# Moving the two fast-unit weight sums (T1 and T3) of both feed-forward up-projections from the Pool engine to the Vector engine

A Trainium2 kernel in raw Bass, reviewed for correctness before it was run.

## The reference

~~~python
import math
import jax, jax.numpy as jnp
from jax import lax
import numpy as np
D_MODEL = 1024
BATCH = 1
SEQ = 512
DEPTH = 1
CHUNK = 64
Q_BLOCK = 128
D_FF = 2816
EPS = 1e-6
GLA_HEADS = 4
GLA_DK = 48
GLA_DV = 96
GLA_RANK = 16
GLA_GATE_NORM = 16.0
DIFF_HEADS = 4
DIFF_DQK = 48
DIFF_DV = 96
CONV_DIM = 256
CONV_WIDTH = 3
NUM_BUCKETS = 32
MAX_DISTANCE = 128
GLA_WIDTH = GLA_HEADS * GLA_DV
DIFF_WIDTH = DIFF_HEADS * DIFF_DV
MIX_WIDTH = GLA_WIDTH + DIFF_WIDTH + CONV_DIM
IN_SPLITS = (GLA_HEADS * GLA_DK, GLA_HEADS * GLA_DK, GLA_WIDTH, GLA_RANK, GLA_WIDTH,
             DIFF_HEADS * 2 * DIFF_DQK, DIFF_HEADS * 2 * DIFF_DQK, DIFF_WIDTH,
             CONV_DIM, CONV_DIM, CONV_DIM)
N_IN = 3088
kernel_name = "hybrid_gla_diffattn_shortconv_macaron"
def rms_norm(x, g):
    xf = x.astype(jnp.float32)
    y = xf * lax.rsqrt(jnp.mean(xf * xf, axis=-1, keepdims=True) + EPS)
    return (y * g.astype(jnp.float32)).astype(x.dtype)
def swiglu(h, w_gate, w_up, w_down):
    return (jax.nn.silu(h @ w_gate) * (h @ w_up)) @ w_down
def t5_bucket(rel):
    nb = NUM_BUCKETS // 2
    max_exact = nb // 2
    ret = (rel > 0).astype(jnp.int32) * nb
    n = jnp.abs(rel)
    nf = jnp.maximum(n, 1).astype(jnp.float32)
    large = max_exact + (jnp.log(nf / max_exact) / math.log(MAX_DISTANCE / max_exact)
                         * (nb - max_exact)).astype(jnp.int32)
    large = jnp.minimum(large, nb - 1)
    return ret + jnp.where(n < max_exact, n, large)
def gla_chunked(q, k, v, g):
    Bsz, S, H, dk = q.shape
    dv = v.shape[-1]
    nc = S // CHUNK
    def to_chunks(t):
        return t.astype(jnp.float32).reshape(Bsz, nc, CHUNK, H, t.shape[-1]).transpose(1, 0, 3, 2, 4)
    qc = to_chunks(q) * (dk ** -0.5)
    kc, vc = to_chunks(k), to_chunks(v)
    bc = jnp.cumsum(to_chunks(g), axis=3)
    causal = jnp.tril(jnp.ones((CHUNK, CHUNK), bool))[:, :, None]
    def step(state, inp):
        qi, ki, vi, bi = inp
        diff = bi[:, :, :, None, :] - bi[:, :, None, :, :]
        decay = jnp.where(causal, jnp.exp(jnp.where(causal, diff, 0.0)), 0.0)
        scores = jnp.einsum('bhtk,bhtsk,bhsk->bhts', qi, decay, ki)
        b_last = bi[:, :, -1:, :]
        o = scores @ vi + jnp.einsum('bhtk,bhkv->bhtv', qi * jnp.exp(bi), state)
        state = (state * jnp.exp(b_last)[:, :, 0, :, None]
                 + jnp.einsum('bhsk,bhsv->bhkv', ki * jnp.exp(b_last - bi), vi))
        return state, o
    state0 = jnp.zeros((Bsz, H, dk, dv), jnp.float32)
    _, o = lax.scan(step, state0, (qc, kc, vc, bc))
    return o.transpose(1, 0, 3, 2, 4).reshape(Bsz, S, H, dv)
def diff_attention(q1, q2, k1, k2, v, lam, rel_bias):
    Bsz, H, S, d = q1.shape
    nq = S // Q_BLOCK
    scale = d ** -0.5
    kpos = jnp.arange(S)
    bias_table = rel_bias.astype(jnp.float32)
    def to_blocks(t):
        return t.reshape(Bsz, H, nq, Q_BLOCK, d).transpose(2, 0, 1, 3, 4)
    def one_block(args):
        i, q1b, q2b = args
        qpos = i * Q_BLOCK + jnp.arange(Q_BLOCK)
        bias = bias_table[t5_bucket(kpos[None, :] - qpos[:, None])].transpose(2, 0, 1)
        allowed = (kpos[None, :] // CHUNK) <= (qpos[:, None] // CHUNK)
        def attn_map(qb, kk):
            s = jnp.einsum('bhqd,bhkd->bhqk', qb, kk) * scale + bias
            return jax.nn.softmax(jnp.where(allowed, s, -jnp.inf), axis=-1)
        p = attn_map(q1b, k1) - lam * attn_map(q2b, k2)
        return jnp.einsum('bhqk,bhkv->bhqv', p, v)
    o = lax.map(one_block, (jnp.arange(nq), to_blocks(q1), to_blocks(q2)))
    return o.transpose(1, 2, 0, 3, 4).reshape(Bsz, H, S, v.shape[-1])
def short_conv(b_gate, c_gate, u, w):
    z = (c_gate * u).astype(jnp.float32)
    y = lax.conv_general_dilated(z, w.astype(jnp.float32)[:, None, :], window_strides=(1,),
                                 padding=[(CONV_WIDTH - 1, 0)],
                                 dimension_numbers=('NWC', 'WIO', 'NWC'),
                                 feature_group_count=CONV_DIM)
    return b_gate.astype(jnp.float32) * y
def hybrid_mixer(h, w_in, gk_up, gk_bias, gla_norm, lq1, lk1, lq2, lk2, diff_subln,
                 rel_bias, conv_w, w_out, lam_init):
    Bsz, S, _ = h.shape
    offsets = [int(o) for o in np.cumsum(IN_SPLITS)[:-1]]
    p = h @ w_in
    (gq, gk, gv, g_lr, g_gate, dq, dk, dv, cb, cc, ch) = jnp.split(p, offsets, axis=-1)
    g = jax.nn.log_sigmoid((g_lr @ gk_up + gk_bias).astype(jnp.float32)) / GLA_GATE_NORM
    o = gla_chunked(gq.reshape(Bsz, S, GLA_HEADS, GLA_DK), gk.reshape(Bsz, S, GLA_HEADS, GLA_DK),
                    gv.reshape(Bsz, S, GLA_HEADS, GLA_DV), g.reshape(Bsz, S, GLA_HEADS, GLA_DK))
    gla_out = (rms_norm(o, gla_norm)
               * jax.nn.silu(g_gate.astype(jnp.float32).reshape(Bsz, S, GLA_HEADS, GLA_DV))
               ).reshape(Bsz, S, GLA_WIDTH)
    def heads(t, d):
        return t.astype(jnp.float32).reshape(Bsz, S, DIFF_HEADS, d).transpose(0, 2, 1, 3)
    q = heads(dq, 2 * DIFF_DQK)
    k = heads(dk, 2 * DIFF_DQK)
    v = heads(dv, DIFF_DV)
    f32 = jnp.float32
    lam = (jnp.exp(jnp.sum(lq1.astype(f32) * lk1.astype(f32)))
           - jnp.exp(jnp.sum(lq2.astype(f32) * lk2.astype(f32))) + lam_init)
    o = diff_attention(q[..., :DIFF_DQK], q[..., DIFF_DQK:], k[..., :DIFF_DQK], k[..., DIFF_DQK:],
                       v, lam, rel_bias)
    diff_out = (rms_norm(o, diff_subln) * (1.0 - lam_init)).transpose(0, 2, 1, 3).reshape(Bsz, S, DIFF_WIDTH)
    conv_out = short_conv(cb, cc, ch, conv_w)
    mixed = jnp.concatenate([gla_out, diff_out, conv_out], axis=-1).astype(h.dtype)
    return mixed @ w_out
def setup_inputs(seed: int = 0) -> dict:
    key = jax.random.key(seed)
    ks = jax.random.split(key, 32)
    f32 = jnp.float32
    def nrm(i, shape, scale):
        return jax.random.normal(ks[i], shape, f32) * scale
    def gain(i, shape):
        return 1.0 + 0.02 * jax.random.normal(ks[i], shape, f32)
    L = DEPTH
    return {
        "x": nrm(0, (BATCH, SEQ, D_MODEL), 1.0),
        "ffn1_norm": gain(1, (L, D_MODEL)),
        "ffn1_gate": nrm(2, (L, D_MODEL, D_FF), D_MODEL ** -0.5),
        "ffn1_up": nrm(3, (L, D_MODEL, D_FF), D_MODEL ** -0.5),
        "ffn1_down": nrm(4, (L, D_FF, D_MODEL), D_FF ** -0.5),
        "mix_norm": gain(5, (L, D_MODEL)),
        "w_in": nrm(6, (L, D_MODEL, N_IN), D_MODEL ** -0.5),
        "gla_gk_up": nrm(7, (L, GLA_RANK, GLA_HEADS * GLA_DK), GLA_RANK ** -0.5),
        "gla_gk_bias": nrm(8, (L, GLA_HEADS * GLA_DK), 0.1),
        "gla_norm": gain(9, (L, GLA_DV)),
        "diff_lambda_q1": nrm(10, (L, DIFF_DQK), 0.1),
        "diff_lambda_k1": nrm(11, (L, DIFF_DQK), 0.1),
        "diff_lambda_q2": nrm(12, (L, DIFF_DQK), 0.1),
        "diff_lambda_k2": nrm(13, (L, DIFF_DQK), 0.1),
        "diff_subln": gain(14, (L, DIFF_DV)),
        "rel_bias": nrm(15, (NUM_BUCKETS, DIFF_HEADS), 0.5),
        "conv_w": nrm(16, (L, CONV_WIDTH, CONV_DIM), CONV_WIDTH ** -0.5),
        "w_out": nrm(17, (L, MIX_WIDTH, D_MODEL), MIX_WIDTH ** -0.5),
        "ffn2_norm": gain(18, (L, D_MODEL)),
        "ffn2_gate": nrm(19, (L, D_MODEL, D_FF), D_MODEL ** -0.5),
        "ffn2_up": nrm(20, (L, D_MODEL, D_FF), D_MODEL ** -0.5),
        "ffn2_down": nrm(21, (L, D_FF, D_MODEL), D_FF ** -0.5),
        "final_norm": gain(22, (D_MODEL,)),
    }
def reference(x, ffn1_norm, ffn1_gate, ffn1_up, ffn1_down, mix_norm, w_in, gla_gk_up,
              gla_gk_bias, gla_norm, diff_lambda_q1, diff_lambda_k1, diff_lambda_q2,
              diff_lambda_k2, diff_subln, rel_bias, conv_w, w_out, ffn2_norm, ffn2_gate,
              ffn2_up, ffn2_down, final_norm):
    for l in range(DEPTH):
        lam_init = 0.8 - 0.6 * math.exp(-0.3 * l)
        x = x + 0.5 * swiglu(rms_norm(x, ffn1_norm[l]), ffn1_gate[l], ffn1_up[l], ffn1_down[l])
        x = x + hybrid_mixer(rms_norm(x, mix_norm[l]), w_in[l], gla_gk_up[l], gla_gk_bias[l],
                             gla_norm[l], diff_lambda_q1[l], diff_lambda_k1[l], diff_lambda_q2[l],
                             diff_lambda_k2[l], diff_subln[l], rel_bias, conv_w[l], w_out[l],
                             lam_init).astype(x.dtype)
        x = x + 0.5 * swiglu(rms_norm(x, ffn2_norm[l]), ffn2_gate[l], ffn2_up[l], ffn2_down[l])
    return rms_norm(x, final_norm)
_drawn_inputs = setup_inputs
def setup_inputs(seed=0):
    import zlib
    import numpy as np
    out = dict(_drawn_inputs(seed))
    spreads = {}
    factors = {'ffn1_norm': 4.591,
     'gla_gk_bias': 4.232,
     'gla_norm': 8.0,
     'diff_subln': 7.666,
     'ffn2_norm': 8.0,
     'final_norm': 2.822}
    for name, (base, spread) in spreads.items():
        noise = np.random.default_rng([zlib.crc32(name.encode()), seed]).standard_normal(out[name].shape)
        drawn = base * np.exp(spread * noise) if base else spread * noise
        out[name] = __import__('jax').numpy.asarray(drawn.astype(out[name].dtype))
    for name, factor in factors.items():
        out[name] = (out[name] * factor).astype(out[name].dtype)
    return out
~~~

## The kernel before

This version passed the check below.

Parts that the change does not touch are left out, as marked.

~~~python
import math
from contextlib import ExitStack
import numpy as np
import concourse.bass as bass
from concourse import mybir
F32 = mybir.dt.float32
F32R = mybir.dt.float32r
U32 = mybir.dt.uint32
ACT = mybir.ActivationFunctionType
ALU = mybir.AluOpType
AX_X = mybir.AxisListType.X
P = 128
D = 1024
S = 512
FF = 2816
KT = D // P
FT = FF // P
NB = S // P
EPS = 1e-6
LAM_INIT = 0.8 - 0.6 * math.exp(0.0)
DK, DV, RANK = 48, 96, 16
HEADS = 4
COPIES = P // HEADS
CHUNK = 64
NCHUNK = S // CHUNK
GW = HEADS * DV
NEG = -1e30
UPW = KT * P
NATW = 3 * GW
SLOTW = max(UPW, NATW)
WARM_UP = 24
HALF = S // 2
HK = KT // 2
HW = HK * P
PLAIN = 4
FAST = FT - PLAIN
T1, T2, T3, T4, U2 = range(5)
GA, GB, GC = slice(T1, T3), slice(T3, T4), slice(T4, U2 + 1)
S1, S2, S3, S4 = range(4)
PAIR_SLABS = 6
DOWN_SLABS = PAIR_SLABS * KT // 2
DOWN_BANKS = [(6, 2), (4, 5)]
PIECES = 4
PIECEW = UPW // PIECES
NAT_DV, NAT_GV, NAT_GATE = range(3)
NAT_PARTS = [(0, 3), (3, 3), (6, 2)]
T_DQK, T_GQ, T_GK, T_CONV = 0, 8, 10, 12
N_T = 18
MIX = ([("N", NAT_DV, k, n) for k, n in NAT_PARTS] + [("T", t) for t in range(T_CONV)]
       + [("N", NAT_GV, k, n) for k, n in NAT_PARTS] + [("N", NAT_GATE, k, n) for k, n in NAT_PARTS]
       + [("T", t) for t in range(T_CONV, N_T)])
NMIX = len(MIX)
UP1 = 0
DN1 = UP1 + 2 * PLAIN + FAST
MX = DN1 + DOWN_SLABS
WO = MX + NMIX
UP2 = WO + KT
DN2 = UP2 + 2 * PLAIN + FAST
END = DN2 + DOWN_SLABS
def hook(j, half):
    return 2 * j + half
H_ATT = hook(5, 0)
UNITS = HEADS * NB
H_Z = hook(13, 0)
H_X = [hook(14, 1), hook(18, 0)]
H_L = [hook(17, 0), hook(20, 1)]
H_ONORM = hook(15, 0)
H_OTR = hook(16, 1)
H_U = hook(22, 0)
H_O = hook(24, 0)
H_GTR = hook(25, 1)
LEVELS = [32, 16, 8, 4, 2, 1]
L_DIAG, L_CUM, L_SUF = 6, 6, 7
L_ORDER = [L_DIAG] + list(range(6))
L_SPLIT = 4
FINAL_ON_DVE = [True, False, True, False, True, False, True, True]
HALF_BANK = [0, 1]
LAST_STAT = [7, 6]
LAST_MEAN, LAST_SPREAD = 4, 12
# ... lines 80 to 98 left out
def build_layer(nc, xT, up_w, down_w, t_w, nat_w, out_w, gains, gk_up, gk_bias, gla_gain, diff_gain,
                lam_qk, rel_bias, conv_w, onehot, decay_mats, level_masks, ident_c, out):
    tvec = nc.dram_tensor("bias_by_distance", (HEADS * COPIES, 5 * P), F32, kind="Internal")
    with ExitStack() as ctx:
        def sb(name, shape, dt=F32, stack=ctx):
            return stack.enter_context(nc.sbuf_tensor(name, shape, dt))
        def sem(name):
            return ctx.enter_context(nc.semaphore(name))
# ... lines 107 to 141 left out
        small = sb("small", [P, 160])
        with ExitStack() as st:
            dbias = sb("dbias", [P, HEADS, S], stack=st)
            dqk = sb("dqk", [P, 2, 2, S], stack=st)
# ... lines 146 to 156 left out
        x = sb("x", [P, KT, S])
        raw = sb("raw", [P, 2, SLOTW])
        rinv = sb("rinv", [P, S])
        sq_sum = sb("sq_sum", [P, S])
# ... lines 161 to 185 left out
        ps = ctx.enter_context(nc.psum_tensor("ps", [P, 8, S], F32))
        ps8 = ps[:, 4:6, :].rearrange("p a (m t) -> p (a m) t", t=P)
        STAT = 7
# ... lines 189 to 193 left out
        A_BANK, B_BANK, C_BANK = (0, 1), (2, 3), (4, 5)
        first_slabs = [(first_raw[:], first_hi[:], first_lo[:]), (raw[:, 1, :], w_hi[:, 1, :], w_lo[:, 1, :])]
        x_loaded = [sem(f"x_loaded{k}") for k in range(KT)]
        start_loaded = sem("start_loaded")
        mix_loaded, masks_loaded = sem("mix_loaded"), sem("masks_loaded")
        bias_stored = sem("bias_stored")
        bias_loaded = sem("bias_loaded")
        raw_loaded = [sem("raw_loaded0"), sem("raw_loaded1")]
        piece_loaded = [sem(f"piece_loaded{q}") for q in range(PIECES)]
        piece_hi, piece_lo = sem("piece_hi"), sem("piece_lo")
# ... lines 204 to 217 left out
        snap_ready = [sem(f"snap{i}_ready") for i in range(3)]
        u_loaded = [sem("u_loaded0"), sem("u_loaded1")]
        ga_hi, gb_hi, gc_hi = sem("ga_hi"), sem("gb_hi"), sem("gc_hi")
        ga_lo, gb_lo, gc_lo = sem("ga_lo"), sem("gb_lo"), sem("gc_lo")
        t1_ready, t2_ready, t3_ready, t4_ready = (sem(f"t{i}_ready") for i in (1, 2, 3, 4))
        c11_added, c11_scaled, c21_scaled = sem("c11_added"), sem("c11_scaled"), sem("c21_scaled")
        c12_done, c22_done = sem("c12_done"), sem("c22_done")
# ... lines 225 to 244 left out
        def level_bank(n):
            return 6 - 2 * (n % 7 // 2 % 2), n % 7 % 2 * NB * CHUNK
        def slot(s):
            return s % 2
        def loads(s):
            return 16 * (s // 2)
        @block.sync
        def _(sp):
            def load(s, src, n=0):
                if not (isinstance(n, int) and s + n < 3):
                    sp.wait_ge(lo_ready, n + (s - 1))
                w = slab_width(s)
                sp.dma_start(raw[:, slot(s), 0:w], src[:, 0:w]).then_inc(raw_loaded[slot(s)], 16)
            def load_unit(f, up0, b, i):
                v = 2 * i + b
                s = up0 + 2 * PLAIN + b
                load(s, up_w[f, v + PLAIN, 0], 2 * i)
                if isinstance(i, int) and i == 0:
                    sp.wait_ge(slab_used, up0 + 2)
                else:
                    sp.wait_ge(gc_lo, v + (FAST * f - 1))
                sp.dma_start(raw_u[:, b, :], up_w[f, v + PLAIN, 1]).then_inc(u_loaded[b], 16)
            def load_ffn(f, up0, dn0):
                for m in range(2 if up0 == 0 else 0, PLAIN):
                    for half in range(2):
                        load(up0 + 2 * m + half, up_w[f, m, half])
                for b in range(2):
                    load_unit(f, up0, b, 0)
                with sp.Fori(1, FAST // 2) as i:
                    for b in range(2):
                        load_unit(f, up0, b, i)
                for d in range(DOWN_SLABS):
                    if d < 2:
# ... lines 278 to 285 left out
            load(3, up_w[0, 1, 1])
            load_ffn(0, UP1, DN1)
            for j, kind in enumerate(MIX):
                if kind[0] == "T":
# ... lines 290 to 292 left out
                if j == 1:
                    sp.wait_ge(bias_stored, 16)
            with sp.Fori(0, KT // 2) as i:
                for half in range(2):
                    load(WO + half, out_w[2 * i + half], 2 * i)
            load_ffn(1, UP2, DN2)
            for c in range(2):
                for k in range(0, KT, 2):
                    on_dve, all_dve = sum(FINAL_ON_DVE[:k + 2]), sum(FINAL_ON_DVE)
                    sp.wait_ge(final_ready, c * all_dve + on_dve)
                    sp.wait_ge(pool_final, min(c * (KT - all_dve) + k + 2 - on_dve, 2 * (KT - all_dve)))
                    sp.dma_start(out[k:k + 2, :, half_tokens(c)].rearrange("k p s -> p k s"),
                                 x[:, k:k + 2, half_tokens(c)]).then_inc(out_stored, 16)
            sp.wait_ge(out_stored, 16 * KT)
        @block.gpsimd
        def _(pool):
            def square_tile(phase, k):
                n = KT * phase
                if isinstance(k, int) and k == 0:
                    pool.wait_ge(stat_ready, 2 * phase)
                    pool.tensor_tensor(sq_sum[:], x[:, 0, :], x[:, 0, :], ALU.mult).then_inc(sq_added, 1)
                    return
                pool.wait_ge(sq_added, n + k)
                tile_sq = lz[:, 0, :] if phase == 2 else sq[:]
                pool.tensor_tensor(tile_sq, x[:, k, :], x[:, k, :], ALU.mult).then_inc(squared, 1)
                pool.wait_ge(squared, (n - phase - (KT - 1)) + k)
                pool.tensor_tensor(sq_sum[:], sq_sum[:], tile_sq, ALU.add).then_inc(sq_added, 1)
            def square_phase(phase):
                pool.wait_ge(x_updated, KT * (phase - 1) + 1)
                square_tile(phase, 0)
                with pool.Fori(1, KT) as k:
                    pool.wait_ge(x_updated, k + (KT * (phase - 1) + 1))
                    square_tile(phase, k)
            pool.memset(ones[:], 1.0 / D).then_inc(consts_set, 1)
            pool.memset(eps_t[:], EPS).then_inc(consts_set, 1)
            pool.memset(one_t[:], 1.0).then_inc(consts_set, 1)
            def sums(f, up0, b, i):
                v = 2 * i + b
                s = up0 + 2 * PLAIN + b
                pool.wait_ge(raw_loaded[slot(s)], 16 * i + loads(s))
                pool.wait_ge(u_loaded[b], 16 * i + 16 * (FAST // 2 * f + 1))
                if not (isinstance(i, int) and v + f == 0):
                    pool.wait_ge(ga_lo, v + FAST * f)
                pool.tensor_tensor(t_raw[:, T1, :], raw[:, slot(s), 0:HW], raw_u[:, b, 0:HW], ALU.add)\
                    .then_inc(t1_ready, 1)
                if not (isinstance(i, int) and v + f == 0):
                    pool.wait_ge(gb_lo, v + FAST * f)
                pool.tensor_tensor(t_raw[:, T3, :], raw_u[:, b, 0:HW], raw_u[:, b, HW:UPW], ALU.add)\
                    .then_inc(t3_ready, 1)
            def unit_sums(f, up0):
                for b in range(2):
                    sums(f, up0, b, 0)
                with pool.Fori(1, FAST // 2) as i:
                    for b in range(2):
                        sums(f, up0, b, i)
            unit_sums(0, UP1)
            pool.wait_ge(start_dve, 2)
            pool.dma_start(tvec.ap(), tv_s).then_inc(bias_stored, 16)
            square_phase(1)
            pool.wait_ge(bias_stored, 16)
            pool.wait_ge(slab_used, MX)
            pool.wait_ge(x_updated, KT)
            for h in range(HEADS):
                for g in range(HEADS):
                    rows = bass.AP(tvec, h * COPIES * 5 * P + P - 1 - g * COPIES, [[5 * P - 1, COPIES], [1, S]])
                    pool.dma_start(dbias[g * COPIES:(g + 1) * COPIES, h, :], rows).then_inc(bias_loaded, 16)
            for dst, src in ((dmat_in, decay_mats), (bias_row, gk_bias), (gkup, gk_up)):
                pool.dma_start(dst, src).then_inc(mix_loaded, 16)
            pool.wait_ge(pv_done, UNITS)
            pool.dma_start(masks[:], level_masks).then_inc(masks_loaded, 16)
            for p in range(2):
                pool.wait_ge(decay_ready, NB * (p + 1))
                pool.wait_ge(tile_copied, T_GK + 2)
                for lv, hs in enumerate(LEVELS):
                    e, g = (a.rearrange("p (n two h) -> p n two h", two=2, h=hs)[:, :, 1, :]
                            for a in (e_dec[:, lv, :], gqk[:, p, :]))
                    pool.tensor_tensor(e, e, g, ALU.mult).then_inc(products_q_ready, 1)
            square_phase(2)
            unit_sums(1, UP2)
            for c in range(2):
                t = half_tokens(c)
                pool.wait_ge(rinv_ready, 4 + c)
                pool.wait_ge(xgain_ready, KT - 1)
                for k in range(KT):
                    if not FINAL_ON_DVE[k]:
                        pool.tensor_tensor(x[:, k, t], x[:, k, t], rinv[:, t], ALU.mult).then_inc(pool_final, 1)
        @block.tensor
        def _(pe):
            def wait_slab(s, n=0):
                pe.wait_ge(lo_ready, n + (s + 1))
            def three(out_ap, a, b, first, last, resumed=False):
                pe.matmul(out_ap, a[0], b[0], start=first, stop=False, skip_group_check=resumed)
                pe.matmul(out_ap, a[0], b[1], start=False, stop=False, skip_group_check=resumed)
                return pe.matmul(out_ap, a[1], b[0], start=False, stop=last, skip_group_check=resumed)
            def part(s, lo, hi):
                return w_hi[:, slot(s), lo:hi], w_lo[:, slot(s), lo:hi]
            def start_lambda():
                pe.wait_ge(rinv_ready, 1)
                pe.wait_ge(start_dve, 1)
                pe.matmul(ps[:, 7, 0:2], ones[0:DK, :], lamprod[:], start=True, stop=True).then_inc(start_mm, 1)
            def start_bias():
                pe.wait_ge(start_loaded, 16 * 7)
                pe.wait_ge(start_act, 1)
                for lo, hi in ((0, S), (S, 5 * P)):
                    last = pe.matmul(ps[:, 6 + lo // S, 0:hi - lo], relb[:], onehot_s[:, lo:hi],
                                     start=True, stop=True)
                last.then_inc(bias_mm, 1)
            def mean_squares(phase):
                pe.wait_ge(sq_added, KT * (phase + 1))
                for b in range(NB):
                    last = pe.matmul(ps[:, STAT, b:b + 1], sq_sum[:, b * P:(b + 1) * P], ones[:, 0:1],
                                     start=True, stop=True)
# ... lines 405 to 426 left out
            def product(s, bank, first_use, n=0, spread_at=None):
                wait_slab(s, n)
                for k in range(KT):
                    if k == spread_at:
                        spread_rms(0)
                    if first_use is not None:
                        pe.wait_ge(xg_lo_ready, first_use + k + 1)
                    last = three(ps[:, bank, :], part(s, k * P, (k + 1) * P), (xg_hi[:, k, :], xg_lo[:, k, :]),
                                 k == 0, k == KT - 1)
                return last
            def ffn_up(f, up0):
                phase = 2 * f
                def pair(m):
                    b = m % 2
                    first = m == 0
                    if m + f >= 2:
                        pe.wait_ge(gate_scaled, PLAIN * f + m - 1)
                        pe.wait_ge(h_ready, FT * f + m - 1)
                    g = up0 + 2 * m
                    last = product(g, b, KT * phase if first else None)
                    last.then_inc(slab_used, 1)
# ... lines 448 to 454 left out
                def blocks(bank, moving, hi, lo, first):
                    for j in range(HK):
                        c = slice(j * P, (j + 1) * P)
                        end = three(ps[:, bank, 0:HALF], (hi[:, c], lo[:, c]), moving[j],
                                    first and j == 0, j == HK - 1, not first)
                    return end
                def x_block(k0, t):
# ... lines 462 to 464 left out
                def m1_m2(i, b):
                    v = 2 * i + b
                    s = up0 + 2 * PLAIN + b
                    g_hi, g_lo = w_hi[:, slot(s), :], w_lo[:, slot(s), :]
                    if isinstance(i, int) and i == 0:
                        pe.wait_ge(gate_scaled, PLAIN * f + PLAIN - 1 + b)
                    else:
                        pe.wait_ge(c21_scaled, v + (FAST * f - 1))
                    wait_slab(s, 2 * i)
                    blocks(A_BANK[b], x_block(0, 0), g_hi[:, 0:HW], g_lo[:, 0:HW], True).then_inc(m1_done, 1)
                    if not (isinstance(i, int) and i == 0):
                        pe.wait_ge(c11_added, v + (FAST * f - 1))
                    blocks(C_BANK[b], x_block(HK, 0), g_hi[:, HW:UPW], g_lo[:, HW:UPW], True)\
                        .then_inc(slab_used, 1)
                def m4_m3(i, b):
# ... lines 480 to 487 left out
                def m6_m5_m7(i, b):
                    v = 2 * i + b
                    if isinstance(i, int) and v == 0:
                        pe.wait_ge(s_lo_ready, HK * (f + 1))
                    pe.wait_ge(ga_lo, v + (FAST * f + 1))
                    pe.wait_ge(snap_ready[0], v + (FAST * f + 1))
                    blocks(A_BANK[b], s_block(S2), sum_hi[:, T2, :], sum_lo[:, T2, :], False)\
                        .then_inc(m6_done, 1)
                    if isinstance(i, int) and i == 0:
                        pe.wait_ge(h_ready, FT * f + PLAIN - 1 + b)
                    else:
                        pe.wait_ge(c12_done, v + (FAST * f - 1))
                    blocks(B_BANK[b], s_block(S1), sum_hi[:, T1, :], sum_lo[:, T1, :], True)\
                        .then_inc(m5_done, 1)
                    pe.wait_ge(gb_lo, v + (FAST * f + 1))
                    pe.wait_ge(snap_ready[1], v + (FAST * f + 1))
                    blocks(A_BANK[b], s_block(S3), sum_hi[:, T3, :], sum_lo[:, T3, :], False)\
                        .then_inc(m7_done, 1)
                if f == 0:
                    first_pair()
                else:
                    pair(0)
                for m in range(1, PLAIN):
                    pair(m)
                    if f == 0 and m == 2:
# ... lines 513 to 518 left out
                if f == 0:
                    start_bias()
                with pe.Fori(1, FAST // 2) as i:
                    m1_m2(i, 0)
                    m4_m3(i - 1, 1)
# ... lines 524 to 803 left out
        def _(act):
# ... lines 805 to 808 left out
            def split_hi(s, n=0):
                if isinstance(s, int) and s >= END:
                    return
                if not (isinstance(n, int) and s + n < 3):
                    act.wait_ge(slab_used, n + (min(s, END - 2) - 1))
                act.wait_ge(raw_loaded[slot(s)], 8 * n + loads(s))
                w = slab_width(s)
                dst = w_hi[:, slot(s), 0:w]
                if isinstance(s, int) and isinstance(n, int) and s >= END - 3:
                    k = KT * (s - (END - 3))
                    dst = last_hi[:, k:k + w // P, :].rearrange("p k c -> p (k c)")
                act.activation(dst, raw[:, slot(s), 0:w], ACT.Copy).then_inc(hi_ready, 1)
            def operand_hi(phase, k, gi):
                act.activation(xg_hi[:, k, :], x[:, k, :], ACT.Copy, scale=gain[:, gi, bass.ds(k, 1)])\
# ... lines 823 to 847 left out
            def copy_rms(phase):
                act.wait_ge(stat_ready, 2 * phase + 2)
                act.activation(rinv[:], ps[:, STAT, :], ACT.Copy).then_inc(rinv_ready, 1)
            def ffn_up(f, up0):
                gi = 2 * f
                def pair(m):
# ... lines 854 to 856 left out
                    if m == 0:
# ... lines 858 to 862 left out
                        copy_rms(2 * f)
                    act.wait_ge(gate_scaled, PLAIN * f + m + 1)
                    act.activation(gate_s[:, m % 2, :], gate_s[:, m % 2, :], ACT.Silu).then_inc(silu_done, 1)
                    if m and m < PLAIN - 1:
# ... lines 867 to 878 left out
                def ga(i, b):
                    v = 2 * i + b
                    act.wait_ge(t2_ready, v + (FAST * f + 1))
                    if not (isinstance(i, int) and v + f == 0):
                        act.wait_ge(m5_done, v + FAST * f)
                    act.activation(sum_hi[:, GA, :], t_raw[:, GA, :], ACT.Copy).then_inc(ga_hi, 1)
                def gb(i, b):
                    v = 2 * i + b
                    act.wait_ge(t3_ready, v + (FAST * f + 1))
                    if not (isinstance(i, int) and v + f == 0):
                        act.wait_ge(m7_done, v + FAST * f)
                    act.activation(sum_hi[:, GB, :], t_raw[:, GB, :], ACT.Copy).then_inc(gb_hi, 1)
                def take(q, i, b, bank, done, used):
                    v = 2 * i + b
# ... lines 893 to 935 left out
            def split_h(f, kk):
                if kk == 0:
                    act.wait_ge(gc_lo, FAST * (f + 1) - 1)
                if kk == 2:
                    act.wait_ge(ga_lo, FAST * (f + 1))
                if kk == 4:
                    act.wait_ge(gc_lo, FAST * (f + 1))
# ... lines 943 to 1107 left out
            def out_tile(i, b):
                m = 2 * i + b
                if isinstance(i, int) and m >= KT - 2:
                    split_hi(WO + m + 2)
                else:
# ... lines 1113 to 1116 left out
            for b in range(2):
                out_tile(0, b)
            with act.Fori(1, KT // 2 - 1) as i:
                for b in range(2):
                    out_tile(i, b)
            for b in range(2):
                out_tile(KT // 2 - 1, b)
            ffn_up(1, UP2)
            ffn_down(1, DN2, None)
        @block.vector
        def _(dve):
# ... lines 1128 to 1132 left out
            def split_lo(s, n=0):
                if isinstance(s, int) and s >= END:
                    return
                dve.wait_ge(hi_ready, n + (s + 1))
                w = slab_width(s)
                lo, hi = w_lo[:, slot(s), 0:w], w_hi[:, slot(s), 0:w]
                if isinstance(s, int) and isinstance(n, int) and s >= END - 3:
                    k = KT * (s - (END - 3))
                    lo, hi = (t[:, k:k + w // P, :].rearrange("p k c -> p (k c)") for t in (last_lo, last_hi))
                dve.tensor_tensor(lo, raw[:, slot(s), 0:w], hi, ALU.subtract).then_inc(lo_ready, 1)
            def operand_lo(phase, k, gi):
                dve.wait_ge(xg_hi_ready, KT * phase + k + 1)
                dve.scalar_tensor_tensor(xg_lo[:, k, :], x[:, k, :], gain[:, gi, bass.ds(k, 1)], xg_hi[:, k, :],
                                         ALU.mult, ALU.subtract).then_inc(xg_lo_ready, 1)
            def final_sum(k):
                dve.wait_ge(final_squared, k + 1)
                if isinstance(k, int) and k == 0:
                    dve.wait_ge(stat_ready, 6)
                    dve.tensor_copy(sq_sum[:], sq[:]).then_inc(sq_added, 1)
                else:
                    dve.wait_ge(sq_added, 3 * KT + k)
                    dve.tensor_tensor(sq_sum[:], sq_sum[:], sq[:], ALU.add).then_inc(sq_added, 1)
            def invert(phase):
                dve.wait_ge(rms_ready, phase + 1)
                result(dve.reciprocal(rnat[:], rnat[:]))
                for b in range(NB):
                    last = dve.tensor_scalar(rinv[:, b * P:(b + 1) * P], ident[:], rnat[:, b:b + 1], float(D),
                                             ALU.mult, ALU.mult)
                last.then_inc(diag_ready, 1)
            def ffn_up(f, up0):
                gi = 2 * f
                def s_operands():
                    for j in range(HK):
                        dve.wait_ge(a1_ready, HK * f + j + 1)
                        dve.scalar_tensor_tensor(s_raw[:, j, S1, :], x[:, HK + j, HALF:S], gain[:, gi, HK + j:HK + j + 1],
                                                 a1[:, j, HALF:S], ALU.mult, ALU.subtract).then_inc(s_diff, 1)
                    dve.tensor_tensor(s_raw[:, :, S3, :], a1[:, :, 0:HALF], a1[:, :, HALF:S], ALU.subtract)
                    dve.wait_ge(s_diff, (HK + 1) * f + HK)
                    dve.scalar_tensor_tensor(s_raw[:, :, S2, :], s_raw[:, :, S1, :], -1.0, a1[:, :, 0:HALF],
                                             ALU.mult, ALU.subtract).then_inc(s_diff, 1)
                    dve.wait_ge(s_diff, (HK + 1) * (f + 1))
                    for j in range(HK):
                        dve.scalar_tensor_tensor(s_raw[:, j, S4, :], x[:, HK + j, 0:HALF],
                                                 neg_gain[:, gi, HK + j:HK + j + 1], s_raw[:, j, S2, :],
                                                 ALU.mult, ALU.subtract).then_inc(s_made, 1)
                def pair(m):
                    b = m % 2
                    s = up0 + 2 * m
                    if m == 0:
                        split_lo(s + (2 if f else 3))
                        invert(2 * f)
                        if f:
                            split_lo(s + 3)
                        dve.wait_ge(rinv_ready, 2 * f + 1)
                    dve.wait_ge(slab_used, s + 1)
                    dve.tensor_tensor(gate_s[:, b, :], ps[:, b, :], rinv[:], ALU.mult).then_inc(gate_scaled, 1)
                    if m == PLAIN - 1:
                        t2(0, 0)
                        t4(0, 0)
                    if m:
                        split_lo(s + 2)
                    if m == PLAIN - 1:
                        ga(0, 0)
                        gb(0, 0)
                    dve.wait_ge(slab_used, s + 2)
                    dve.wait_ge(silu_done, FT * f + m + 1)
                    dve.tensor_tensor(h[:, m, :], gate_s[:, b, :], ps[:, 2 + b, :], ALU.mult).then_inc(h_ready, 1)
                    if m and m < PLAIN - 1:
                        split_lo(s + 3)
                    if m == 1:
                        s_operands()
                    if m == 2:
                        for j in range(HK):
                            dve.wait_ge(s_hi_ready, HK * f + j + 1)
                            dve.tensor_tensor(s_lo[:, j, :, :], s_raw[:, j, :, :], s_hi[:, j, :, :], ALU.subtract)\
                                .then_inc(s_lo_ready, 1)
                def t2(i, b):
                    v = 2 * i + b
                    dve.wait_ge(t1_ready, v + (FAST * f + 1))
                    dve.tensor_tensor(t_raw[:, T2, :], t_raw[:, T1, :], raw_u[:, b, HW:UPW], ALU.add)\
                        .then_inc(t2_ready, 1)
                def t4(i, b):
                    v = 2 * i + b
                    dve.wait_ge(t3_ready, v + (FAST * f + 1))
                    dve.wait_ge(t2_ready, v + (FAST * f + 1))
                    dve.tensor_tensor(raw_u[:, b, 0:HW], t_raw[:, T2, :], raw[:, slot(up0 + 2 * PLAIN + b), HW:UPW],
                                      ALU.add).then_inc(t4_ready, 1)
                def ga(i, b):
                    dve.wait_ge(ga_hi, 2 * i + b + (FAST * f + 1))
                    dve.tensor_tensor(sum_lo[:, GA, :], t_raw[:, GA, :], sum_hi[:, GA, :], ALU.subtract)\
                        .then_inc(ga_lo, 1)
                def gb(i, b):
                    dve.wait_ge(gb_hi, 2 * i + b + (FAST * f + 1))
                    dve.tensor_tensor(sum_lo[:, GB, :], t_raw[:, GB, :], sum_hi[:, GB, :], ALU.subtract)\
                        .then_inc(gb_lo, 1)
                def gc(i, b):
                    dve.wait_ge(gc_hi, 2 * i + b + (FAST * f + 1))
                    dve.tensor_tensor(sum_lo[:, GC, :], raw_u[:, b, :].rearrange("p (a c) -> p a c", a=2),
                                      sum_hi[:, GC, :], ALU.subtract).then_inc(gc_lo, 1)
                def c22(i, b):
                    v = 2 * i + b
                    dve.wait_ge(snap_ready[2], v + (FAST * f + 1))
                    dve.scalar_tensor_tensor(h[:, PLAIN + v, HALF:S], ps[:, B_BANK[b], 0:HALF], -1.0, snap[:, 2, :],
                                             ALU.mult, ALU.subtract).then_inc(c22_done, 1)
                def c21(i, b):
                    v = 2 * i + b
                    dve.wait_ge(m4_done, v + (FAST * f + 1))
                    dve.tensor_tensor(gate_s[:, b, HALF:S], ps[:, A_BANK[b], 0:HALF], rinv[:, HALF:S], ALU.mult)\
                        .then_inc(c21_scaled, 1)
                def c12(i, b):
                    v = 2 * i + b
                    dve.wait_ge(m3_done, v + (FAST * f + 1))
                    dve.scalar_tensor_tensor(h[:, PLAIN + v, 0:HALF], ps[:, B_BANK[b], 0:HALF], -1.0, snap[:, 1, :],
                                             ALU.mult, ALU.subtract).then_inc(c12_done, 1)
                def gated(i, b):
                    v = 2 * i + b
                    dve.wait_ge(c12_done, v + (FAST * f + 1))
                    dve.wait_ge(c22_done, v + (FAST * f + 1))
                    dve.wait_ge(silu_done, v + (FT * f + PLAIN + 1))
                    dve.tensor_tensor(h[:, PLAIN + v, :], h[:, PLAIN + v, :], gate_s[:, b, :], ALU.mult)\
                        .then_inc(h_ready, 1)
                def unit(i, b, prev, following):
                    v = 2 * i + b
                    s = up0 + 2 * PLAIN + b
                    if prev:
                        c22(*prev)
                        ga(i, b)
                        gb(i, b)
                    dve.wait_ge(snap_ready[0], v + (FAST * f + 1))
                    dve.wait_ge(slab_used, 2 * i + (s + 1))
                    dve.tensor_tensor(gate_s[:, b, 0:HALF], ps[:, C_BANK[b], 0:HALF], snap[:, 0, :], ALU.add)\
                        .then_inc(c11_added, 1)
                    if following:
                        t2(*following)
                    dve.wait_ge(c11_added, v + (FAST * f + 1))
                    dve.tensor_tensor(gate_s[:, b, 0:HALF], gate_s[:, b, 0:HALF], rinv[:, 0:HALF], ALU.mult)\
                        .then_inc(c11_scaled, 1)
                    if prev:
                        c21(*prev)
                        c12(*prev)
                    gc(i, b)
                    if following:
                        t4(*following)
                    if prev:
                        gated(*prev)
                    if following:
                        split_lo(s + 1, 2 * i)
                    else:
                        split_lo(s + 2 * i + 1)
                for m in range(PLAIN):
                    pair(m)
                unit(0, 0, None, (0, 1))
                unit(0, 1, (0, 0), (1, 0))
                if f == 0:
                    start()
                with dve.Fori(1, FAST // 2 - 1) as i:
                    unit(i, 0, (i - 1, 1), (i, 1))
                    unit(i, 1, (i, 0), (i + 1, 0))
                last = FAST // 2 - 1
                unit(last, 0, (last - 1, 1), (last, 1))
                unit(last, 1, (last, 0), None)
                c22(last, 1)
                split_h(f, 0)
                split_h(f, 1)
                c21(last, 1)
                c12(last, 1)
                split_lo(up0 + 2 * PLAIN + FAST + 1)
                gated(last, 1)
            def split_h(f, kk):
                dve.wait_ge(h_hi_ready, FT * f + kk + 1)
                dve.tensor_tensor(h_lo[:, kk, :], h[:, kk, :], h_hi[kk], ALU.subtract).then_inc(h_lo_ready, 1)
            def update(k, bank, scale):
                dve.scalar_tensor_tensor(x[:, k, :], ps[:, bank, :], scale, x[:, k, :], ALU.mult, ALU.add)\
                    .then_inc(x_updated, 1)
            def ffn_down(f, dn0, gi):
                phase = 2 * f + 1
                def tile(m, used):
# ... lines 1310 to 1313 left out
                    dve.wait_ge(down_scaled, KT * f + m + 1)
                    dve.tensor_tensor(x[:, m, :], x[:, m, :], gate_s[:, b, :], ALU.add).then_inc(x_updated, 1)
                    if gi is None:
                        final_sum(m)
# ... lines 1318 to 1330 left out
                for d in range(3, DOWN_SLABS):
                    if dn0 + d + 2 < dn0 + DOWN_SLABS or gi is not None:
                        split_lo(dn0 + d + 2)
                    q, i = divmod(d, PAIR_SLABS)
# ... lines 1335 to 1344 left out
            def last_half(c):
# ... lines 1346 to 1349 left out
                dve.wait_ge(down_scaled, 2 * KT + c)
                dve.tensor_tensor(x[:, KT - 1, t], x[:, KT - 1, t], gate_s[:, 0, t], ALU.add).then_inc(x_updated, 1)
                dve.wait_ge(rms_ready, 4 + c)
                b = slice(half_blocks(c)[0], half_blocks(c)[-1] + 1)
# ... lines 1354 to 1375 left out
            for k in range(1, KT):
                dve.wait_ge(start_squared, k)
                dve.wait_ge(sq_added, k)
                dve.tensor_tensor(sq_sum[:], sq_sum[:], start_sq[k], ALU.add).then_inc(sq_added, 1)
            dve.wait_ge(gain_loaded, 16)
            dve.tensor_scalar(neg_gain[:], gain[:], -1.0, None, ALU.mult)
            dve.wait_ge(start_loaded, 16 * 7)
            dve.tensor_tensor(lamprod[:], lamin[:, 0:4:2], lamin[:, 1:4:2], ALU.mult).then_inc(start_dve, 1)
            def start():
# ... lines 1385 to 1392 left out
                result(dve.tensor_tensor(lam[:, 2:3], lam[:, 0:1], lam[:, 1:2], ALU.subtract))
                result(dve.tensor_scalar(lam[:, 3:4], lam[:, 2:3], LAM_INIT, None, ALU.add))
            ffn_up(0, UP1)
            ffn_down(0, DN1, 1)
            def copy_tile(t, j):
# ... lines 1398 to 1412 left out
            def attention_max(n):
# ... lines 1414 to 1419 left out
                for mp in range(2):
                    last = dve.tensor_tensor_reduce(
                        out=u[:, n % 3, mp, 0:w], in0=ps[:, 4 + mp, 0:w], in1=dbias[:, h, S - w:S], scale=1.0,
                        scalar=-3e38, op0=ALU.add, op1=ALU.max, accum_out=small[:, col + mp:col + mp + 1])
                last.then_inc(scores_read, 1)
                dve.wait_ge(scores_read, n + 1)
# ... lines 1426 to 1437 left out
            def gates():
                dve.wait_ge(z_ready, 1)
                dve.tensor_tensor(glog, ps[:, 4:6, :].rearrange("p a (b f) -> p (a b) f", f=2 * P),
                                  bias_row[:, None, :].to_broadcast([P, NB, 2 * P]), ALU.add).then_inc(z_added, 1)
                dve.wait_ge(z_act, 3)
                dve.scalar_tensor_tensor(glog_flat, glog_flat, 0.0, gate_tmp,
# ... lines 1444 to 1645 left out
def kernel(**inputs):
# ... lines 1647 to 1701 left out
    args = [nc.dram_tensor(n, v.shape, F32, kind="ExternalInput").ap() for n, v in arrays.items()]
    out = nc.dram_tensor("out", (KT, P, S), F32, kind="ExternalOutput").ap()
# ... lines 1704 to 1707 left out
~~~

## The change

Each fast unit of the up-projection forms sums of gate and up weight blocks for a Strassen-like block product. Pool used to compute T1 and T3, and the Vector engine then derived T2 from T1 and T4 from T2. The change computes T1 and T3 on the Vector engine too, immediately ahead of `t2` for the same unit, and keeps the existing semaphores. This removes a cross-engine handoff per unit and leaves Pool free to go straight to the bias store and the squares.

~~~diff
--- before.py
+++ after.py
@@ -325,28 +325,8 @@
                     square_tile(phase, k)
             pool.memset(ones[:], 1.0 / D).then_inc(consts_set, 1)
             pool.memset(eps_t[:], EPS).then_inc(consts_set, 1)
             pool.memset(one_t[:], 1.0).then_inc(consts_set, 1)
-            def sums(f, up0, b, i):
-                v = 2 * i + b
-                s = up0 + 2 * PLAIN + b
-                pool.wait_ge(raw_loaded[slot(s)], 16 * i + loads(s))
-                pool.wait_ge(u_loaded[b], 16 * i + 16 * (FAST // 2 * f + 1))
-                if not (isinstance(i, int) and v + f == 0):
-                    pool.wait_ge(ga_lo, v + FAST * f)
-                pool.tensor_tensor(t_raw[:, T1, :], raw[:, slot(s), 0:HW], raw_u[:, b, 0:HW], ALU.add)\
-                    .then_inc(t1_ready, 1)
-                if not (isinstance(i, int) and v + f == 0):
-                    pool.wait_ge(gb_lo, v + FAST * f)
-                pool.tensor_tensor(t_raw[:, T3, :], raw_u[:, b, 0:HW], raw_u[:, b, HW:UPW], ALU.add)\
-                    .then_inc(t3_ready, 1)
-            def unit_sums(f, up0):
-                for b in range(2):
-                    sums(f, up0, b, 0)
-                with pool.Fori(1, FAST // 2) as i:
-                    for b in range(2):
-                        sums(f, up0, b, i)
-            unit_sums(0, UP1)
             pool.wait_ge(start_dve, 2)
             pool.dma_start(tvec.ap(), tv_s).then_inc(bias_stored, 16)
             square_phase(1)
             pool.wait_ge(bias_stored, 16)
@@ -367,9 +347,8 @@
                     e, g = (a.rearrange("p (n two h) -> p n two h", two=2, h=hs)[:, :, 1, :]
                             for a in (e_dec[:, lv, :], gqk[:, p, :]))
                     pool.tensor_tensor(e, e, g, ALU.mult).then_inc(products_q_ready, 1)
             square_phase(2)
-            unit_sums(1, UP2)
             for c in range(2):
                 t = half_tokens(c)
                 pool.wait_ge(rinv_ready, 4 + c)
                 pool.wait_ge(xgain_ready, KT - 1)
@@ -1186,8 +1165,10 @@
                         dve.wait_ge(rinv_ready, 2 * f + 1)
                     dve.wait_ge(slab_used, s + 1)
                     dve.tensor_tensor(gate_s[:, b, :], ps[:, b, :], rinv[:], ALU.mult).then_inc(gate_scaled, 1)
                     if m == PLAIN - 1:
+                        t1(0, 0)
+                        t3(0, 0)
                         t2(0, 0)
                         t4(0, 0)
                     if m:
                         split_lo(s + 2)
@@ -1205,8 +1186,21 @@
                         for j in range(HK):
                             dve.wait_ge(s_hi_ready, HK * f + j + 1)
                             dve.tensor_tensor(s_lo[:, j, :, :], s_raw[:, j, :, :], s_hi[:, j, :, :], ALU.subtract)\
                                 .then_inc(s_lo_ready, 1)
+                def t1(i, b):
+                    s = up0 + 2 * PLAIN + b
+                    dve.wait_ge(raw_loaded[slot(s)], 16 * i + loads(s))
+                    dve.wait_ge(u_loaded[b], 16 * i + 16 * (FAST // 2 * f + 1))
+                    if not (isinstance(i, int) and 2 * i + b + f == 0):
+                        dve.wait_ge(ga_lo, 2 * i + b + FAST * f)
+                    dve.tensor_tensor(t_raw[:, T1, :], raw[:, slot(s), 0:HW], raw_u[:, b, 0:HW], ALU.add)\
+                        .then_inc(t1_ready, 1)
+                def t3(i, b):
+                    if not (isinstance(i, int) and 2 * i + b + f == 0):
+                        dve.wait_ge(gb_lo, 2 * i + b + FAST * f)
+                    dve.tensor_tensor(t_raw[:, T3, :], raw_u[:, b, 0:HW], raw_u[:, b, HW:UPW], ALU.add)\
+                        .then_inc(t3_ready, 1)
                 def t2(i, b):
                     v = 2 * i + b
                     dve.wait_ge(t1_ready, v + (FAST * f + 1))
                     dve.tensor_tensor(t_raw[:, T2, :], t_raw[:, T1, :], raw_u[:, b, HW:UPW], ALU.add)\
@@ -1262,8 +1256,10 @@
                     dve.wait_ge(slab_used, 2 * i + (s + 1))
                     dve.tensor_tensor(gate_s[:, b, 0:HALF], ps[:, C_BANK[b], 0:HALF], snap[:, 0, :], ALU.add)\
                         .then_inc(c11_added, 1)
                     if following:
+                        t1(*following)
+                        t3(*following)
                         t2(*following)
                     dve.wait_ge(c11_added, v + (FAST * f + 1))
                     dve.tensor_tensor(gate_s[:, b, 0:HALF], gate_s[:, b, 0:HALF], rinv[:, 0:HALF], ALU.mult)\
                         .then_inc(c11_scaled, 1)
~~~

## The check

The check is the build for the chip, then a run in the instruction-level simulator with its race detector on. The run must end, and the outputs must be finite and agree with the reference within bounds. The ways it can end:

A. it passes
B. a data race: two accesses to the same memory (SBUF, PSUM or DRAM) that nothing orders, a PSUM bank conflict among them
C. a semaphore race: a wait that different increments can meet, or an increment or clear that is not ordered with a wait and can change what the wait sees
D. deadlock or hang: instructions wait on each other for ever, whether the build finds the cycle, the simulator stops, or the run times out
E. NaN or inf turns up in an output or on the way
F. wrong values: finite, but they differ from the reference by more than the check allows
G. a read of memory that was never written or still holds another tile's data, or an access out of bounds
H. the build refuses the kernel: no space, an operand or instruction that the hardware rules do not allow, or a check of the builder such as low-precision accumulation
I. the chip stops the program with an error

## The review, before the run

**Deadlock on the Vector queue (the main risk).** Pool ran ahead on its own queue, whereas now the waits on loads sit in the in-order Vector stream.
- `t1` and `t3` stand directly before `t2` of the same unit. `t2` already blocked there on `t1_ready`, which Pool raised only after `raw_loaded`, `u_loaded` and `ga_lo`. Those waits therefore block no earlier than before.
- The one wait that moves ahead of `t2` is `gb_lo`, in `t3`. For unit v+1 it needs gb of units 0..v. `unit` runs `gb(i, b)` first, and `pair(PLAIN - 1)` runs `gb(0, 0)` before `unit(0, 0, None, (0, 1))`.
- Gate slab of unit v+1: SP waits for `lo_ready` through unit v-1's slab, which was split at the end of unit v-2.
- Up slab of unit v+1: SP waits for `gc_lo` of v, and gc of unit v-1 ran in unit v-1.
- First unit: slab up0+8 needs the lows of slabs through up0+6. `pair(2)` has split up0+6 and up0+7. `raw_u` needs `slab_used` at up0+2, while the Vector engine has already seen up0+7.

**Counts.** `t1` and `t3` run for (0,0) in `pair`, then (0,1) and (1,0). The loop i=1..7 covers (1,1) to (8,0), and `unit(last, 0, ...)` covers (8,1). That is 18 per layer, equal to FAST. In layer 1 the first unit waits for `ga_lo` and `gb_lo` at 18, already reached.

**DMA thresholds.** Slab 8 is the fourth counted load of slot 0, and `loads(8)` is 64. UP2 is 85, so layer 1's first unit is slab 93 in slot 1. Its 46 loads give 736, equal to `loads(93)`; slab 94 gives 752. `u_loaded` starts at 16 and at 160. Passing `i + 1` as `i` gives 16(i+1)+64, the right value. The next DMA on each semaphore follows `lo_ready` or `gc_lo`, both raised after the wait in question, so no later increment can satisfy it.

**Data hazards.**
- T1 rewritten: old readers are `t2`, ACT's ga and the Vector ga. `ga_lo` closes all three.
- T3 rewritten: ACT's gb and the Vector gb are closed by `gb_lo`.
- T1 to T2 on one engine: `t2` keeps `dve.wait_ge(t1_ready, ...)`, so the read-after-write has a semaphore and does not rest on queue order.
- `raw_u[:, b, 0:HW]`, overwritten by `t4`: `t4` waits for `t3_ready` and `t2_ready`, and `t2` waited for `t1_ready`. Both older reads have finished.
- `raw` reloaded: `t1` and `t4` precede the `split_lo` that releases the slab.
- `t3` has no `u_loaded` wait of its own, but always follows `t1` of the same unit on the same queue.

**Pool after the removal.** The `tvec` store still waits for `start_dve` at 2; it may only start earlier. `square_phase(1)` waits for `x_updated`, which the Vector engine raises after the whole up-projection. The final multiply waits for `rinv_ready` and `xgain_ready`, which come long after the removed sums.

**Order once inherited from Pool's queue.** In layer 1, T1 used to follow Pool's products and `square_phase(2)` in program order. The Vector engine now gets that order because `mean_squares(2)` waits for all of `sq_added` and `invert(2)` waits for `rms_ready`. Reuse of mixer memory under `t_raw` would thus stay ordered.

**Legality and numerics.** These are fp32 adds over the same slices. Both inputs are in SBUF and span all partitions from 0, the same form as `t2`. No PSUM is involved. The adds themselves are unchanged.

**Least trust.** The Vector loop gains a few runtime wait values (`16 * i + ...` for two units) on top of many others. Register room in the builder cannot be seen here. Hidden allocations that alias `t_raw` or `raw_u` are the second doubt, though `t2` and `t4` already wrote those buffers from the same places.

Chances: A 88%, B 3%, C 1%, D 3%, E 0.5%, F 1%, G 0.5%, H 2.5%, I 0.5%.

Forecast: A.

## The result

The version passed the check. It also gave the right result on a Trainium2 chip.

## An earlier try

An earlier version of this change failed with a data race:

~~~text
RaceCondition: Single-core race (core 0)
WRITE(t_raw) without proper synchronization with prior op READ(t_raw) which is DVE instruction #63, but this WRITE is only synchronized with DVE instructions through #62.
Prior Instruction I-5901 : DVE TensorTensor wait:S[ga_hi]>=1 out=[dt.float32r@sum_lo_set:[[2560, 128], [1, 1024]]] in=[dt.float32@t_raw_set:[[1536, 128], [1, 1024]], dt.float32r@sum_hi_set:[[2560, 128], [1, 1024]]] op=AluOpType.subtract  update:S[ga_lo]++1
Current Instruction I-5912 : DVE TensorTensor wait:S[u_loaded1]>=16 out=[dt.float32@t_raw_set:[[1536, 128], [1, 512]]] in=[dt.float32@raw_set+1152:[[2304, 128], [1, 512]], dt.float32@raw_u_set+1024:[[2048, 128], [1, 512]]] op=AluOpType.add  update:S[t1_ready]++1
~~~

From that version to this one:

~~~diff
--- before.py
+++ after.py
@@ -1185,21 +1185,25 @@
                     if m == 2:
                         for j in range(HK):
                             dve.wait_ge(s_hi_ready, HK * f + j + 1)
                             dve.tensor_tensor(s_lo[:, j, :, :], s_raw[:, j, :, :], s_hi[:, j, :, :], ALU.subtract)\
                                 .then_inc(s_lo_ready, 1)
                 def t1(i, b):
                     s = up0 + 2 * PLAIN + b
                     dve.wait_ge(raw_loaded[slot(s)], 16 * i + loads(s))
                     dve.wait_ge(u_loaded[b], 16 * i + 16 * (FAST // 2 * f + 1))
+                    if not (isinstance(i, int) and 2 * i + b + f == 0):
+                        dve.wait_ge(ga_lo, 2 * i + b + FAST * f)
                     dve.tensor_tensor(t_raw[:, T1, :], raw[:, slot(s), 0:HW], raw_u[:, b, 0:HW], ALU.add)\
                         .then_inc(t1_ready, 1)
                 def t3(i, b):
+                    if not (isinstance(i, int) and 2 * i + b + f == 0):
+                        dve.wait_ge(gb_lo, 2 * i + b + FAST * f)
                     dve.tensor_tensor(t_raw[:, T3, :], raw_u[:, b, 0:HW], raw_u[:, b, HW:UPW], ALU.add)\
                         .then_inc(t3_ready, 1)
                 def t2(i, b):
                     v = 2 * i + b
                     dve.wait_ge(t1_ready, v + (FAST * f + 1))
                     dve.tensor_tensor(t_raw[:, T2, :], t_raw[:, T1, :], raw_u[:, b, HW:UPW], ALU.add)\
                         .then_inc(t2_ready, 1)
                 def t4(i, b):
                     v = 2 * i + b
~~~

## Which parts matter

Each of these was run through the same check:

- the change without its part at lines 329 to 348 (from `def sums(f, up0, b, i):`) of the kernel before: failed with a data race ("RaceCondition: Single-core race (core 0) / WRITE(t_raw) without proper synchronization with prior op WRITE(t_raw) which is Pool instruction #9, but this WRITE is only synchronized with Pool instructions through #7. / Prior Instruction I-416 :  PL TensorTensor wait:S[u_loaded0]>=16 out=[dt.float32@t_raw_set:[[1536, 128], [1, 512]]] in=[dt.float32@raw_set:[[2304, 128], [1, 512]], dt.float32@raw_u_set:[[2048, 128], [1, 512]]] op=AluOpType.add  update:S[t1_ready]++1")

## Why

**T1 against the previous unit's subtraction.** `t1` overwrites `t_raw[:, T1, :]`. Since `GA` is `slice(T1, T3)`, the Vector engine's own `ga` reads that block. Both now sit on one engine, and the check does not accept queue order for this pair. What orders them is `dve.wait_ge(ga_lo, 2 * i + b + FAST * f)`, a wait on the increment that `ga` raises.

The earlier try decides this. It lacked the two waits, and the detector named a read of `t_raw` that ended in `update:S[ga_lo]++1`. The write was synchronised "only ... with DVE instructions through #62", while the read was #63. The first `ga` waits for `ga_hi` at 1, so the read belongs to unit (0, 0). The write waits for `u_loaded1` at 16 and reads `raw` at +1152, which is slot 1, so it is `t1(0, 1)`, called from `unit(0, 0, None, (0, 1))`. `snap_ready[0]` and `slab_used`, waited for in between, did not cover the read.

The same wait also covers the other old readers. `ga` ran after `ga_hi`, which ACT raised after reading T1 and T2, and ACT had waited for `t2_ready`.

**T3 against gb.** The shape is identical: `gb` reads T3 and raises `gb_lo`, and `t3` waits for it. The earlier try stopped at T1, so a version with only the `ga_lo` wait was not run.

**The threshold must be v, not v + 1.** For unit v, the counts needed are those of units 0 to v-1. In code order, `ga(i, b)` and `gb(i, b)` of the current unit come before `t1(*following)`. `pair(PLAIN - 1)` does the same for unit (0, 0). A threshold one higher would have the Vector engine wait for a `ga` or `gb` that stands later in its own queue: a hang by reading, not run. The guard skips the wait only for the very first unit. In layer 1, the first unit asks for 18, which the 18 units of layer 0 have raised.

**Exactly one producer.** The Pool block had to go in the same edit. With it left in, the check reported `WRITE(t_raw)` against a prior Pool write that raised `t1_ready`, known only through Pool #7 while the write was #9. The later instruction is not printed. In layer 0, whose call is in the part left in, `t1_ready` would also have been raised twice per unit, making `t2`'s wait meaningless; that run stopped before showing this.

**T1 to T2.** Producer and consumer are now on the same engine. `t2` still begins with `dve.wait_ge(t1_ready, ...)`, and `t4` still waits for `t3_ready` and `t2_ready`. Dropping `t1_ready` as redundant would leave a read-after-write with no semaphore of its own. This was not run.

**Load waits in an in-order queue.** `t1` blocks the Vector engine on `raw_loaded` and `u_loaded`. The first fast slab, up0+8, is loaded after the lows through up0+6, and by the end of `pair(2)` the Vector engine has split those and up0+7, before `pair(3)` reaches `t1(0, 0)`. Later slabs need a low part split two units back, and `raw_u` needs the `gc_lo` of the unit before the current one. Nothing the loads wait for stands behind `t1`. The passing run agrees.

**Not settled.** The runs do not show whether `gb_lo` is strictly needed, nor whether the change saves time. The memory that `t_raw` and `raw_u` may share with other phases lies in lines left out. The pass says the detector found no conflict there.

## On a chip

This version also gave the right result on a Trainium2 chip, so little is left open for it. No chip run is shown for the earlier try, and "VectorE: DVE Perf Modes" in the Trainium skill reports stale data only for unsynchronised same-engine reads after writes, so whether its missing wait on a write after a read would have spoiled values there rests on nothing shown.

## The review in hindsight

The forecast was right. The deciding step was "T1 rewritten: old readers are `t2`, ACT's ga and the Vector ga. `ga_lo` closes all three", followed by the matching line for T3. It listed the Vector engine's own `ga` as a reader needing a semaphore. That is the pair on which the earlier try failed.

The note that T1 to T2 "does not rest on queue order" applies the same rule to the read after the write. The deadlock part placed `gb(i, b)` before the moved `t3` in code order and so closed the one wait that had moved ahead of `t2`. The remaining doubts concerned the builder's register room and hidden aliases in lines left out. The build and the run settled them as far as the check can see.

## What to carry to other kernels

When work moves from one engine to another, carry over every wait that guarded its inputs and its output buffer, including waits on the engine that now does the work. In the earlier try, a write after a read on one in-order engine was reported as a race until the writer waited for the reader's own increment. Remove the old producer in the same edit, since leaving it in was also a race. Then check that no carried wait needs an increment that stands later in the new queue, or one from another engine or a load that itself waits for such an increment.
